# Convolution and index-selected attention layer followed by product-key expert retrieval

A Trainium2 kernel in raw Bass, and a series of changes to it. Each change is traced through the code, then its result is given.

The kernel runs one layer on 256 tokens of width 2048: index scores pick 64 keys per token for a 16-head causal attention, a gated 31-tap convolution runs beside it, and a product-key expert stage follows the output projection. Weights pass through a four-slot `ring` in units of 2048 columns, and PE counts each used unit in `w_used`. For each head pair `hp` PE runs `qk`, `logits`, `turn` and `values`, ACT copies q and k, takes the exponentials and copies the turned probabilities to `pT`, and DVE runs `softmax_in` and `heads_out`. The pairs are pipelined, so `values(hp - 1)` follows `logits(hp)` on PE, and `ps[6]` and `pT` have one buffer each. Counting semaphores such as `turned`, `pt_copied`, `pv_done` and `att_done` order the engines.

## The inputs

The reference program's inputs, by name, type and shape:

~~~text
x: float32 [1, 256, 2048]
w_in: float32 [1, 2048, 6224]
w_out: float32 [1, 2048, 2048]
b_out: float32 [1, 2048]
dw_w: float32 [1, 31, 1024]
dw_b: float32 [1, 1024]
conv_ln_g: float32 [1, 1024]
conv_ln_b: float32 [1, 1024]
rel_bias: float32 [32, 16]
ln1_g: float32 [1, 2048]
ln1_b: float32 [1, 2048]
peer_wq: float32 [1, 2048, 2048]
peer_sub_keys: float32 [1, 8, 2, 128, 128]
peer_u: float32 [1, 16384, 2048]
peer_v: float32 [1, 16384, 2048]
ln2_g: float32 [1, 2048]
ln2_b: float32 [1, 2048]
~~~

## The kernel

This version passes the check below. Parts that the changes do not touch are left out, as marked.

~~~python
from contextlib import ExitStack
import concourse.bass as bass
import numpy as np
from concourse import mybir
F32 = mybir.dt.float32
I32 = mybir.dt.int32
U32 = mybir.dt.uint32
ALU = mybir.AluOpType
ACT = mybir.ActivationFunctionType
AX = mybir.AxisListType
P = 128
D = 2048
S = 256
TI = S // P
KC = D // P
DC = D // 2
CC = DC // P
TAPS = 31
HD = 64
NH = 16
NSEL = 64
BUCKETS = 32
MAX_DIST = 128
PH = 8
PK = 128
TOP = 16
SLOTS = PH * TOP
EPS = 1e-5
ALPHA = 2.0 ** 0.25
NEG = -1.0e30
FILL = -1.0e37
TAKEN = -3.0e38
UNIT = 2048
RING = 4
U_IDX, U_GLU, U_V, U_QK, U_OUT, U_WQ, U_END = 0, 8, 24, 32, 48, 64, 80
KWCOL = P + NH
SKEW = S + P - 1
G = 4
RG = 2
GROUPS = SLOTS // G
def layer(nc, xT, x_tok, w_stream, w_kw, w_sub, conv_p, cln, bucket1h, rel_bias,
          b_out, ln1_col, ln_rows, u_tab, v_tab, out):
    with ExitStack() as ctx:
        def sb(name, shape, dt=F32):
            return ctx.enter_context(nc.sbuf_tensor(name, shape, dt))
        def sem(name):
            return ctx.enter_context(nc.semaphore(name))
        psum = ctx.enter_context(nc.psum_tensor("psum", [P, 8, 512], F32))
        ps = [psum[:, i, :] for i in range(8)]
        def span(i):
            return slice(0, S) if i else slice(S, S + P)
        region = sb("region", [P, 2 * RG * G * D])
        place = [0]
        def part(cols):
            place[0] += cols
            assert place[0] <= 2 * RG * G * D
            return region[:, place[0] - cols:place[0]]
        scratch = sb("scratch", [P, 6560])
        at = {"attention": 0, "peer": 0}
        def tmp(half, cols):
            at[half] += cols
            assert at[half] <= 6560
            return scratch[:, at[half] - cols:at[half]]
        x_cols = part(KC * S)
        xT_sb = x_cols.rearrange("p (c t) -> p c t", c=KC)
        ring = [part(UNIT) for _ in range(RING)]
        bias = part(NH * S).rearrange("p (h s) -> p h s", h=NH)
        v_sb = part(TI * DC).rearrange("p (b c) -> p b c", b=TI)
        att = part(TI * DC).rearrange("p (i c) -> p i c", i=TI)
        cat_cols = part(2 * CC * S)
        catT = cat_cols.rearrange("p (c t) -> p c t", c=2 * CC)
        skew = cat_cols.rearrange("p (h s) -> p h s", h=NH)
        conv_cols = part(CC * S)
# ... lines 74 to 79 left out
        u_ring = [region[:, k * D:(k + 1) * D] for k in range(RG * G)]
        v_ring = [region[:, (RG * G + k) * D:(RG * G + k + 1) * D] for k in range(RG * G)]
        x1 = sb("x1", [P, TI, D])
        rows = sb("ln_rows_sb", [P, 2, D])
        ident = sb("ident", [P, P])
        ident_a = sb("ident_alpha", [P, P])
        flip = sb("flip", [P, P])
        mean_w = sb("mean_w", [P, P])
        ones_row = sb("ones_row", [1, P])
        iota_i = sb("iota_i", [P, TI * TOP * TOP], I32)
        iota_f = sb("iota_f", [P, TI * TOP * TOP])
        onehot = sb("onehot", [BUCKETS, SKEW])
        relb = sb("relb", [BUCKETS, NH])
        dist_row = sb("dist_row", [NH, SKEW])
        conv_sb = sb("conv_sb", [P, CC * (TAPS + 1)])
        conv_c = sb("conv_c", [P, TAPS + 1])
        cln_sb = sb("cln_sb", [P, 2 * CC])
        ln1c = sb("ln1c", [P, 2 * KC])
        eps = sb("eps", [P, 1])
        kidxT = sb("kidxT", [P, S])
        widx = sb("widx", [P, TI * NH])
        qidx = [tmp("attention", S) for k in range(2)]
        rel = [tmp("attention", 2 * (S + P)).rearrange("p (j s) -> p j s", j=2) for k in range(2)]
        acc = [tmp("attention", P), tmp("attention", S)]
        acc_b = [tmp("attention", P), tmp("attention", S)]
        best8 = [sb("best8_0", [P, 8]), sb("best8_1", [P, 8])]
        mask = [tmp("attention", P), tmp("attention", S)]
        sig = [tmp("attention", S) for k in range(2)]
        cbuf = tmp("attention", TAPS - 1 + S)
        cacc = tmp("attention", S)
        rstd_c = tmp("attention", S)
        qT = tmp("attention", S)
        kT = tmp("attention", S)
        lg = [tmp("attention", 2 * P).rearrange("p (j s) -> p j s", j=2), tmp("attention", 2 * S).rearrange("p (j s) -> p j s", j=2)]
        mx = sb("mx", [P, 4])
        nm = sb("nm", [P, 4])
        rsum = [sb(f"rsum{k}", [P, 4]) for k in range(2)]
        rinv = sb("rinv", [P, 4])
        pT = [tmp("attention", 2 * P), tmp("attention", 4 * P)]
        stats = sb("stats", [P, TI * 4, 6])
        mv = sb("mv", [P, TI, 2])
        sd = sb("sd", [P, TI])
        rstd = sb("rstd", [P, TI])
        qc = [tmp("peer", S) for k in range(2)]
        sw = [tmp("peer", TI * PK).rearrange("p (i k) -> p i k", i=TI) for k in range(2)]
        sw2 = tmp("peer", TI * PK).rearrange("p (i k) -> p i k", i=TI)
        val = [sb(f"val{c}", [P, TI, TOP]) for c in range(2)]
        idx = [sb(f"idx{c}", [P, TI, TOP], U32) for c in range(2)]
        idxf = [sb(f"idxf{c}", [P, TI, TOP]) for c in range(2)]
        cand = tmp("peer", TI * TOP * TOP).rearrange("p (i k) -> p i k", i=TI)
        cand2 = tmp("peer", TI * TOP * TOP).rearrange("p (i k) -> p i k", i=TI)
        pos = sb("pos", [P, TI, TOP], U32)
        posp = [sb(f"posp{c}", [P, TI * TOP], U32) for c in range(2)]
        posf = [sb(f"posf{c}", [P, TI * TOP]) for c in range(2)]
        pick = [sb(f"pick{c}", [P, TI * TOP]) for c in range(2)]
        hit = [tmp("peer", TI * TOP * TOP).rearrange("p (r j) -> p r j", j=TOP) for c in range(2)]
        gate = sb("gate", [P, TI, SLOTS])
        gsum = sb("gsum", [P, TI * PH])
# ... lines 138 to 141 left out
        gel = [sb(f"gel{k}", [P, G]) for k in range(RG)]
        diag = [tmp("peer", G * P).rearrange("p (j t) -> p j t", j=G) for k in range(RG)]
        row_scratch = nc.dram_tensor("dist_rows", (NH, SKEW), F32, kind="Internal").ap()
        x_in, kw_in, small_in, row_in, sub_in, b_in, row2_in = (
# ... lines 146 to 148 left out
        out_done = sem("out_done")
        pool_const = sem("pool_const")
        causal = sem("causal")
        dve_step = sem("dve_step")
        w_used = sem("w_used")
        kw_done, kw_copied = sem("kw_done"), sem("kw_copied")
        qidx_copied, score_done, relu_done, idx_added = (sem(n) for n in ("qidx_copied", "score_done", "relu_done", "idx_added"))
        row_done, row_copied, flip_done, bias_copied = (sem(n) for n in ("row_done", "row_copied", "flip_done", "bias_copied"))
        iota_done = sem("iota_done")
# ... lines 158 to 162 left out
        qk_copied, logit_done, logit_read, max_done, exp_done = (
            sem(n) for n in ("qk_copied", "logit_done", "logit_read", "max_done", "exp_done"))
        turned, pt_copied, pv_done, att_done = sem("turned"), sem("pt_copied"), sem("pv_done"), sem("att_done")
        att_turned, att_copied, mix_read = sem("att_turned"), sem("att_copied"), sem("mix_read")
        var1, sd1, xn_done, xn_turned, x1T_done, x1_done = (
# ... lines 168 to 175 left out
        passed = {e: sem(f"passed_{e}") for e in ("pe", "act", "dve", "pool")}
        block = ctx.enter_context(nc.Block())
        @block.sync
        def _(sp):
# ... lines 180 to 193 left out
        def _(pool):
# ... lines 195 to 199 left out
            pool.memset(eps[:, :], EPS)
            pool.iota(iota_i[:, :].rearrange("p (r j) -> p r j", j=TOP), [[0, TI * TOP], [1, TOP]], channel_multiplier=0).then_inc(pool_const, 1)
            pool.wait_ge(pool_const, 1)
            pool.affine_select(out=ident[:, :], in_=ident[:, :], compare_op=ALU.not_equal, fill=1.0,
                               base=0, pattern=[[-1, P]], channel_multiplier=1)
            pool.affine_select(out=ident_a[:, :], in_=ident_a[:, :], compare_op=ALU.not_equal, fill=ALPHA,
                               base=0, pattern=[[-1, P]], channel_multiplier=1)
            pool.affine_select(out=flip[:, :], in_=flip[:, :], compare_op=ALU.not_equal, fill=1.0,
                               base=-(P - 1), pattern=[[1, P]], channel_multiplier=1).then_inc(pool_const, 1)
            pool.wait_ge(w_used, 2)
            pool.dma_start(x1[:, :, :], x_tok.rearrange("(i p) d -> p i d", p=P)).then_inc(row_in, 16)
# ... lines 211 to 213 left out
            for i in range(TI):
                pool.wait_ge(scored, i + 1)
                pool.affine_select(out=acc[i][:, :], in_=acc[i][:, :], compare_op=ALU.is_ge, fill=FILL,
                                   base=i * P, pattern=[[-1, (i + 1) * P]], channel_multiplier=1).then_inc(causal, 1)
            for i in range(TI):
# ... lines 219 to 227 left out
            for i in range(TI):
                with pool.Fori(0, GROUPS // RG) as r:
                    for k in range(RG):
                        g = r * RG + (k + i * GROUPS)
                        pool.wait_ge(dots_done, g + 1)
                        pool.wait_ge(y_done, g + 1)
                        pool.sem_inc(passed["pool"], 1)
                        pool.tensor_copy(eslot[k][:, :], eid[:, i, bass.ds((r * RG + k) * G, G)]).then_inc(eslot_done, 1)
                        pool.wait_ge(eslot_done, g + 1)
                        pool.sem_inc(passed["pool"], 1)
                        for tab, dst, land in ((u_tab, u_ring, u_in), (v_tab, v_ring, v_in)):
                            for j in range(G):
# ... lines 240 to 244 left out
        def _(pe):
            def unit_in(u, k):
                pe.wait_ge(w_in[k], (u - k) * (16 // RING) + 16)
            def project(u, k, dst, cols):
                unit_in(u, k)
                w = ring[k].rearrange("p (c n) -> p c n", c=KC)
                for c in range(KC):
                    last = pe.matmul(dst, w[:, c, :], cols[:, c, :], start=c == 0, stop=c == KC - 1)
                last.then_inc(w_used, 1)
            pe.wait_ge(small_in, 16 * 6)
            pe.matmul(ps[7][0:NH, 0:SKEW], relb[:, :], onehot[:, :], start=True, stop=True).then_inc(row_done, 1)
            pe.wait_ge(x_in, 64)
            pe.wait_ge(kw_in, 16)
            for c in range(KC):
                pe.matmul(ps[0][:, 0:S], kw[:, c, 0:P], xT_sb[:, c, :], start=c == 0, stop=c == KC - 1)
            for i in range(TI):
                for c in range(KC):
                    last = pe.matmul(ps[1][:, i * NH:(i + 1) * NH], xT_sb[:, c, i * P:(i + 1) * P], kw[:, c, P:KWCOL],
                                     start=c == 0, stop=c == KC - 1)
            last.then_inc(kw_done, 1)
            pe.wait_ge(kw_copied, 2)
            def index_scores(u, k):
                pe.wait_ge(qidx_copied, u + 3)
                pe.wait_ge(relu_done, u + 1)
                for i in range(TI):
                    for j in range(2):
                        n = (i + 1) * P
                        last = pe.matmul(ps[2 + 2 * j + k % 2][:, span(i)],
                                         qidx[k % 2][j * HD:(j + 1) * HD, i * P:(i + 1) * P],
                                         kidxT[j * HD:(j + 1) * HD, 0:n], start=True, stop=True)
                last.then_inc(score_done, 1)
            with pe.Fori(0, CC // RING) as r:
                for k in range(RING):
                    u = r * RING + k
                    pe.wait_ge(qidx_copied, u + 1)
                    project(u, k, ps[k % 2][:, 0:S], xT_sb)
                    if k:
                        index_scores(u - 1, k - 1)
                index_scores(r * RING + (RING - 1), RING - 1)
            pe.wait_ge(skew_in, 16)
            pe.wait_ge(pool_const, 2)
            for n in range(8):
                pe.wait_ge(bias_copied, max(n - 1, 0))
                pe.matmul(ps[6 + n % 2][:, :], flip[:, :], cat_cols[:, n * 512:(n + 1) * 512],
                          start=True, stop=True).then_inc(flip_done, 1)
            pe.wait_ge(relu_done, CC + 2)
            with pe.Fori(0, CC // 2) as r:
                for k in range(2):
                    pe.wait_ge(glu_done, r * 2 + (k + 1))
                    for part_ in range(2):
                        s = 2 * k + part_
                        project(r * RING + (U_GLU + s), s, ps[s][:, 0:S], xT_sb)
            pe.wait_ge(bias_copied, 8)
            for n in range(2):
                for q in range(RING):
                    unit_in(U_V + n * RING + q, q)
                    w = ring[q].rearrange("p (c n) -> p c n", c=4)
                    for c in range(4):
                        for i in range(TI):
                            last = pe.matmul(ps[4 + 2 * n + i][:, :], xT_sb[:, 4 * q + c, i * P:(i + 1) * P], w[:, c, :],
                                             start=q + c == 0, stop=q + c == 6)
                    last.then_inc(w_used, 1)
            pe.wait_ge(conv_done, CC)
            pe.wait_ge(v_copied, 4)
            for c in range(CC):
                last = pe.matmul(ps[7][:, 0:S], mean_w[:, :], convT[:, c, :], start=c == 0, stop=c == CC - 1)
            last.then_inc(mean_done, 1)
            def qk(hp, k):
                pe.wait_ge(qk_copied, hp * 2)
                project(hp * 2 + U_QK, 2 * k, ps[0][:, 0:S], xT_sb)
                project(hp * 2 + (U_QK + 1), 2 * k + 1, ps[1][:, 0:S], xT_sb)
            def logits(hp):
                pe.wait_ge(qk_copied, hp * 2 + 2)
                pe.wait_ge(logit_read, hp)
                for i in range(TI):
                    n = (i + 1) * P
                    for j in range(2):
                        last = pe.matmul(ps[2 + j][:, span(i)], qT[j * HD:(j + 1) * HD, i * P:(i + 1) * P],
                                         kT[j * HD:(j + 1) * HD, 0:n], start=True, stop=True)
                last.then_inc(logit_done, 1)
            def turn(hp):
                pe.wait_ge(exp_done, hp * 4 + 4)
                for i in range(TI):
                    for j in range(2):
                        for b in range(i + 1):
                            last = pe.transpose(ps[4 + i][:, (j * (i + 1) + b) * P:(j * (i + 1) + b + 1) * P],
                                                lg[i][:, j, b * P:(b + 1) * P], ident[:, :])
                last.then_inc(turned, 1)
            def values(hp):
                pe.wait_ge(pt_copied, hp * 2 + 2)
                pe.wait_ge(att_done, hp)
                for i in range(TI):
                    for j in range(2):
                        for b in range(i + 1):
                            last = pe.matmul(ps[6][:, (2 * i + j) * HD:(2 * i + j + 1) * HD],
                                             pT[i][:, (j * (i + 1) + b) * P:(j * (i + 1) + b + 1) * P],
                                             v_sb[:, b, bass.ds(hp * P + j * HD, HD)], start=b == 0, stop=b == i)
                last.then_inc(pv_done, 1)
            pe.wait_ge(glu_done, CC + 2)
            qk(0, 0)
            logits(0)
            pe.wait_ge(squared, 1)
            for c in range(CC):
                last = pe.matmul(ps[7][:, 0:S], mean_w[:, :], sq_cols[:, c * S:(c + 1) * S], start=c == 0, stop=c == CC - 1)
            last.then_inc(var_done, 1)
            with pe.Fori(0, 3) as r:
                for k in range(2):
                    hp = r * 2 + (k + 1)
                    qk(hp, 1 - k)
                    turn(hp - 1)
                    logits(hp)
                    values(hp - 1)
            qk(7, 1)
            turn(6)
            logits(7)
            values(6)
            turn(7)
            values(7)
            pe.wait_ge(att_done, CC)
            for m in range(4):
                for c in range(2):
                    for i in range(TI):
                        last = pe.transpose(ps[2 + m][:, (2 * c + i) * P:(2 * c + i + 1) * P],
                                            att[:, i, (2 * m + c) * P:(2 * m + c + 1) * P], ident[:, :])
                last.then_inc(att_turned, 1)
            pe.wait_ge(b_in, 16)
            for n in range(4):
                bank = 6 if n % 2 else 0
                pe.wait_ge(mix_read, max(n - 1, 0) * TI)
                for i in range(TI):
                    pe.matmul(ps[bank + i][:, :], ones_row[:, :], b_row[:, n * 512:(n + 1) * 512], start=True, stop=False)
                for q in range(RING):
                    unit_in(U_OUT + n * RING + q, q)
                    if n == 0 and q == 0:
                        pe.wait_ge(conv_out, CC)
                    if n == 0 and q == 2:
                        pe.wait_ge(att_copied, 4)
                    w = ring[q].rearrange("p (c n) -> p c n", c=4)
                    for c in range(4):
                        for i in range(TI):
                            last = pe.matmul(ps[bank + i][:, :], catT[:, 4 * q + c, i * P:(i + 1) * P], w[:, c, :],
                                             start=False, stop=q + c == 6)
                    last.then_inc(w_used, 1)
# ... lines 388 to 395 left out
            def key_scores(u, k):
                pe.wait_ge(qc_copied, u + 3)
                pe.wait_ge(key_copied, u + 1)
                for i in range(TI):
                    last = pe.matmul(ps[2 + k % 2][:, i * PK:(i + 1) * PK], qc[k % 2][:, i * P:(i + 1) * P],
                                     sub[:, bass.ds(u * PK, PK)], start=True, stop=True)
                last.then_inc(key_done, 1)
# ... lines 403 to 431 left out
        def _(act):
            act.dma_start(relb[:, :], rel_bias).then_inc(small_in, 16)
            act.dma_start(onehot[:, :], bucket1h).then_inc(small_in, 16)
            act.dma_start(conv_sb[:, :], conv_p).then_inc(small_in, 16)
            act.dma_start(cln_sb[:, :], cln).then_inc(small_in, 16)
            act.dma_start(ln1c[:, 0:KC], ln1_col[0]).then_inc(small_in, 16)
            act.dma_start(ln1c[:, KC:2 * KC], ln1_col[1]).then_inc(small_in, 16)
            act.sem_inc(qidx_copied, 2)
            act.sem_inc(relu_done, 2)
            act.sem_inc(qc_copied, 2)
            act.sem_inc(key_copied, 2)
            act.wait_ge(row_done, 1)
            act.activation(dist_row[:, :], ps[7][0:NH, 0:SKEW], ACT.Copy).then_inc(row_copied, 1)
            act.wait_ge(row_copied, 1)
            act.dma_start(row_scratch, dist_row[:, :]).then_inc(row_out, 16)
            act.wait_ge(row_out, 16)
            act.dma_start(skew, bass.AP(tensor=row_scratch.tensor, offset=0, ap=[[1, P], [SKEW, NH], [1, S]])).then_inc(skew_in, 16)
            act.wait_ge(kw_done, 1)
            act.activation(kidxT[:, :], ps[0][:, 0:S], ACT.Copy).then_inc(kw_copied, 1)
            act.activation(widx[:, :], ps[1][:, 0:TI * NH], ACT.Copy).then_inc(kw_copied, 1)
            def relu(u):
                b = u % 2
                act.wait_ge(score_done, u + 1)
                if u >= 2:
                    act.wait_ge(idx_added, u - 1)
                for j in range(2):
                    last = act.activation(rel[b][:, j, :], ps[2 + 2 * j + b][:, 0:S + P], ACT.Relu)
                last.then_inc(relu_done, 1)
            for u in range(CC):
                act.wait_ge(w_used, U_IDX + u + 1)
                if u >= 2:
                    act.wait_ge(score_done, u - 1)
                act.activation(qidx[u % 2][:, :], ps[u % 2][:, 0:S], ACT.Copy).then_inc(qidx_copied, 1)
                if u % RING:
                    relu(u - 1)
                if u % RING == RING - 1:
                    relu(u)
            for n in range(8):
                act.wait_ge(flip_done, n + 1)
                act.activation(bias[:, 2 * n:2 * n + 2, :].rearrange("p h s -> p (h s)"), ps[6 + n % 2][:, :], ACT.Copy).then_inc(bias_copied, 1)
            for c in range(CC):
                act.wait_ge(w_used, U_GLU + 2 * c + 2)
                if c >= 2:
                    act.wait_ge(glu_done, c - 1 + 2)
                act.activation(sig[c % 2][:, :], ps[2 * (c % 2) + 1][:, 0:S], ACT.Sigmoid).then_inc(sig_done, 1)
            for n in range(2):
                act.wait_ge(w_used, U_V + RING * (n + 1))
                for i in range(TI):
                    act.activation(v_sb[:, i, n * 512:(n + 1) * 512], ps[4 + 2 * n + i][:, :], ACT.Copy).then_inc(v_copied, 1)
            act.wait_ge(centred, 1)
            act.activation(sq_cols, conv_cols, ACT.Square).then_inc(squared, 1)
            def qk_copy(hp):
                act.wait_ge(w_used, hp * 2 + (U_QK + 1))
                act.wait_ge(logit_done, hp)
                act.activation(qT[:, :], ps[0][:, 0:S], ACT.Copy, scale=HD ** -0.5).then_inc(qk_copied, 1)
                act.wait_ge(w_used, hp * 2 + (U_QK + 2))
                act.activation(kT[:, :], ps[1][:, 0:S], ACT.Copy).then_inc(qk_copied, 1)
            def exps(hp, b):
                act.wait_ge(max_done, hp + 1)
                for i in range(TI):
                    for j in range(2):
                        a = 2 * i + j
                        act.activation(lg[i][:, j, :], lg[i][:, j, :], ACT.Exp, bias=nm[:, a:a + 1],
                                       accum_out=rsum[b][:, a:a + 1]).then_inc(exp_done, 1)
            def pt_copy(hp):
                act.wait_ge(turned, hp + 1)
                act.wait_ge(pv_done, hp)
                act.activation(pT[0][:, :], ps[4][:, 0:2 * P], ACT.Copy).then_inc(pt_copied, 1)
                act.activation(pT[1][:, :], ps[5][:, :], ACT.Copy).then_inc(pt_copied, 1)
            qk_copy(0)
            exps(0, 0)
            act.wait_ge(var_done, 1)
            act.activation(rstd_c[:, :], ps[7][:, 0:S], ACT.Sqrt, bias=eps[:, :]).then_inc(sd_done, 1)
            act.wait_ge(normed, 1)
            for c in range(CC):
                act.activation(catT[:, c, :], convT[:, c, :], ACT.Silu, scale=cln_sb[:, c:c + 1],
                               bias=cln_sb[:, CC + c:CC + c + 1]).then_inc(conv_out, 1)
            with act.Fori(0, 3) as r:
                for k in range(2):
                    hp = r * 2 + (k + 1)
                    qk_copy(hp)
                    pt_copy(hp - 1)
                    exps(hp, 1 - k)
            qk_copy(7)
            pt_copy(6)
            exps(7, 1)
            pt_copy(7)
            for m in range(4):
                act.wait_ge(att_turned, m + 1)
# ... lines 521 to 529 left out
            def key_copy(u):
                act.wait_ge(key_done, u + 1)
                if u >= 2:
                    act.wait_ge(key_used, u - 1)
                act.activation(sw[u % 2][:, :, :].rearrange("p i k -> p (i k)"), ps[2 + u % 2][:, 0:TI * PK], ACT.Copy).then_inc(key_copied, 1)
# ... lines 535 to 545 left out
            def gelus(first, last, i):
                with act.Fori(first, last) as r:
                    for k in range(RG):
                        act.wait_ge(dots_done, r * RG + (k + i * GROUPS + 1 + RG))
                        act.activation(gel[k][:, :], dots[k][:, :], ACT.Gelu).then_inc(gelu_done, 1)
            def sd_rows(i):
                act.wait_ge(var2, i + 1)
                act.activation(sd[:, i:i + 1], mv[:, i, 1:2], ACT.Sqrt, bias=eps[:, :]).then_inc(sd2, 1)
            gelus(0, GROUPS // RG, 0)
            gelus(0, 2, 1)
            sd_rows(0)
            gelus(2, GROUPS // RG, 1)
            sd_rows(1)
        @block.vector
        def _(dve):
            steps = [0]
            def link(ins):
                steps[0] += 1
                ins.then_inc(dve_step, 1)
                dve.wait_ge(dve_step, steps[0])
            dve.sem_inc(glu_done, 2)
            dve.sem_inc(dots_done, RG)
            dve.sem_inc(y_done, RG)
            dve.memset(cbuf[:, :], 0.0)
            for i in range(TI):
                dve.memset(acc[i][:, :], 0.0)
            dve.wait_ge(pool_const, 1)
            link(dve.tensor_copy(iota_f[:, :], iota_i[:, :]))
            dve.wait_ge(kw_copied, 2)
            for u in range(CC):
                dve.wait_ge(relu_done, 2 + u + 1)
                for j in range(2):
                    for i in range(TI):
                        h = i * NH + 2 * u + j
                        last = dve.scalar_tensor_tensor(out=acc[i][:, :], in0=rel[u % 2][:, j, span(i)], scalar=widx[:, h:h + 1],
                                                        in1=acc[i][:, :], op0=ALU.mult, op1=ALU.add)
                    if j == 0:
                        link(last)
                last.then_inc(idx_added, 1)
                dve.wait_ge(idx_added, u + 1)
            for i in range(TI):
                dve.sem_inc(scored, 1)
            dve.wait_ge(causal, TI)
            a, b = acc, acc_b
            for n in range(NSEL // 8):
                for i in range(TI):
                    last = dve.max(best8[i][:, :], a[i][:, :])
                link(last)
                for i in range(TI):
                    last = dve.match_replace(b[i][:, :], best8[i][:, :], a[i][:, :], TAKEN)
                link(last)
                a, b = b, a
            for i in range(TI):
                dve.tensor_scalar(mask[i][:, :], a[i][:, :], TAKEN / 2, NEG, ALU.is_gt, ALU.mult).then_inc(masked, 1)
            dve.wait_ge(small_in, 16 * 6)
            for c in range(CC):
                dve.wait_ge(sig_done, c + 1)
                dve.tensor_copy(conv_c[:, :], conv_sb[:, c * (TAPS + 1):(c + 1) * (TAPS + 1)])
                dve.tensor_tensor(cbuf[:, TAPS - 1:], ps[2 * (c % 2)][:, 0:S], sig[c % 2][:, :], ALU.mult).then_inc(glu_done, 1)
                dve.wait_ge(glu_done, c + 3)
                link(dve.tensor_scalar(cacc[:, :], cbuf[:, 0:S], conv_c[:, 0:1], conv_c[:, TAPS:TAPS + 1], ALU.mult, ALU.add))
                for t in range(1, TAPS - 1):
                    link(dve.scalar_tensor_tensor(out=cacc[:, :], in0=cbuf[:, t:t + S], scalar=conv_c[:, t:t + 1],
                                                  in1=cacc[:, :], op0=ALU.mult, op1=ALU.add))
                dve.scalar_tensor_tensor(out=convT[:, c, :], in0=cbuf[:, TAPS - 1:], scalar=conv_c[:, TAPS - 1:TAPS],
                                         in1=cacc[:, :], op0=ALU.mult, op1=ALU.add).then_inc(conv_done, 1)
                dve.wait_ge(conv_done, c + 1)
            dve.wait_ge(mean_done, 1)
            for c in range(CC):
                last = dve.tensor_tensor(convT[:, c, :], convT[:, c, :], ps[7][:, 0:S], ALU.subtract)
            last.then_inc(centred, 1)
            def softmax_in(hp):
                dve.wait_ge(logit_done, hp + 1)
                for i in range(TI):
                    last = dve.tensor_tensor(lg[i][:, :, :], psum[:, 2:4, span(i)],
                                             bias[:, 2 * hp:2 * hp + 2, P - i * P:S], ALU.add)
                last.then_inc(logit_read, 1)
                dve.wait_ge(logit_read, hp + 1)
                for i in range(TI):
                    for j in range(2):
                        last = dve.tensor_tensor_reduce(lg[i][:, j, :], lg[i][:, j, :], mask[i][:, :], 1.0, -3.4e38,
                                                        ALU.add, ALU.max, mx[:, 2 * i + j:2 * i + j + 1])
                link(last)
                dve.tensor_scalar(nm[:, :], mx[:, :], -1.0, None, ALU.mult).then_inc(max_done, 1)
            def heads_out(hp):
                dve.wait_ge(pv_done, hp + 1)
                link(dve.reciprocal(rinv[:, :], rsum[hp % 2][:, :]))
                dve.tensor_tensor(att[:, :, hp * P:(hp + 1) * P].rearrange("p i (j d) -> p i j d", j=2),
                                  ps[6][:, 0:4 * HD].rearrange("p (i j d) -> p i j d", i=2, j=2),
                                  rinv[:, :].rearrange("p (i j o) -> p i j o", i=2, o=1).to_broadcast([P, 2, 2, HD]),
                                  ALU.mult).then_inc(att_done, 1)
            dve.wait_ge(bias_copied, 8)
            dve.wait_ge(causal, 2 * TI)
            softmax_in(0)
            dve.wait_ge(sd_done, 1)
            link(dve.reciprocal(cacc[:, :], rstd_c[:, :]))
            dve.wait_ge(squared, 1)
            for c in range(CC):
                last = dve.tensor_tensor(convT[:, c, :], convT[:, c, :], cacc[:, :], ALU.mult)
            last.then_inc(normed, 1)
            for hp in range(1, CC):
                softmax_in(hp)
                heads_out(hp - 1)
            heads_out(CC - 1)
            dve.wait_ge(row_in, 16 * 3)
            for n in range(4):
                dve.wait_ge(w_used, U_OUT + RING * (n + 1))
                for i in range(TI):
                    x_n = x1[:, i, n * 512:(n + 1) * 512]
                    dve.scalar_tensor_tensor(out=x_n, in0=x_n, scalar=ALPHA, in1=ps[(6 if n % 2 else 0) + i][:, :],
                                             op0=ALU.mult, op1=ALU.add).then_inc(mix_read, 1)
                dve.wait_ge(mix_read, TI * (n + 1))
# ... lines 658 to 671 left out
            for i in range(TI):
                dve.tensor_tensor(x1[:, i, :], x1[:, i, :], rows[:, 1, :], ALU.add).then_inc(x1_done, 1)
            def top16(vals, ids, src, tmp):
                for i in range(TI):
                    last = dve.max(vals(i)[:, 0:8], src[:, i, :])
                link(last)
                for i in range(TI):
                    dve.max_index(ids[:, i, 0:8], vals(i)[:, 0:8], src[:, i, :])
                    last = dve.match_replace(tmp[:, i, :], vals(i)[:, 0:8], src[:, i, :], TAKEN)
                link(last)
                for i in range(TI):
                    last = dve.max(vals(i)[:, 8:16], tmp[:, i, :])
                link(last)
                for i in range(TI):
                    last = dve.max_index(ids[:, i, 8:16], vals(i)[:, 8:16], tmp[:, i, :])
                return last
            iota_v = iota_f[:, :].rearrange("p (r j) -> p r j", j=TOP)
            for u in range(2 * PH):
# ... lines 690 to 719 left out
                link(dve.scalar_tensor_tensor(out=eid[:, :, h * TOP:(h + 1) * TOP], in0=pick[0][:, :].rearrange("p (i r) -> p i r", i=TI),
                                              scalar=float(PK), in1=pick[1][:, :].rearrange("p (i r) -> p i r", i=TI),
                                              op0=ALU.mult, op1=ALU.add))
            dve.sem_inc(picked, 1)
            gate_v = gate[:, :, :].rearrange("p i (h r) -> p (i h) r", h=PH)
            link(dve.tensor_copy(gsum[:, :], gate_v[:, :, 0]))
# ... lines 726 to 768 left out
def _bucket_onehot():
    half = BUCKETS // 2
    d = np.maximum(S - 1 - np.arange(SKEW), 0)
    large = half + (np.log(np.maximum(d, 1).astype(np.float32) / np.float32(half))
                    / np.float32(np.log(MAX_DIST / half)) * np.float32(BUCKETS - half)).astype(np.int32)
    b = np.where(d < half, d, np.minimum(large, BUCKETS - 1))
    return (np.arange(BUCKETS)[:, None] == b[None, :]).astype(np.float32)
def kernel(x, w_in, w_out, b_out, dw_w, dw_b, conv_ln_g, conv_ln_b, rel_bias,
           ln1_g, ln1_b, peer_wq, peer_sub_keys, peer_u, peer_v, ln2_g, ln2_b):
    import concourse.bacc as _bacc
    from concourse.bass_utils import run_bass_kernel_spmd as _run
    def tiles(w):
        return np.asarray(w).reshape(KC, P, -1, P).transpose(2, 1, 0, 3).reshape(-1, P, UNIT)
    def strips(w):
        return np.asarray(w).reshape(4, 4, P, -1, 512).transpose(3, 0, 2, 1, 4).reshape(-1, P, UNIT)
    def pair(a, b):
        return np.stack([tiles(a), tiles(b)], 1).reshape(-1, P, UNIT)
    def cols(v, n):
        return np.asarray(v).reshape(n, P).T
    w = np.asarray(w_in)[0]
    c_q, c_k, c_v, c_qi, c_ki, c_wi = 2 * DC, 3 * DC, 4 * DC, 5 * DC, 6 * DC, 6 * DC + HD
    stream = np.concatenate([tiles(w[:, c_qi:c_ki]), pair(w[:, 0:DC], w[:, DC:2 * DC]), strips(w[:, c_v:c_qi]),
                             pair(w[:, c_q:c_k], w[:, c_k:c_v]), strips(np.asarray(w_out)[0]), tiles(np.asarray(peer_wq)[0])])
# ... lines 792 to 813 left out
    for name, a in ins.items():
        a = np.ascontiguousarray(a)
        arrays[f"in_{name}"] = a
        args[name] = nc.dram_tensor(f"in_{name}", a.shape, mybir.dt.from_np(a.dtype), kind="ExternalInput").ap()
    args["out"] = nc.dram_tensor("out_dram", (S, D), F32, kind="ExternalOutput").ap()
    layer(nc, **args)
    r = _run(nc, [arrays], core_ids=[0])
    return r.results[0]["out_dram"].reshape(1, S, D)
~~~

## The check

Each version is built for the chip and then run in the instruction-level simulator with its race detector on. The run must end, and the outputs must be finite and agree with the reference within bounds. A version can fail by a data race (a PSUM bank conflict among them), a semaphore race, a deadlock, NaN or inf, wrong values, a read of memory that it has not written, or a refusal by the build. The simulator fills memory that was never written with NaN and refuses most reads of bytes that still belong to an earlier tile.

## Change 1, to the kernel above

~~~diff
--- before.py
+++ after.py
@@ -332,7 +332,7 @@
                 last.then_inc(turned, 1)
             def values(hp):
                 pe.wait_ge(pt_copied, hp * 2 + 2)
-                pe.wait_ge(att_done, hp)
+                pe.wait_ge(att_done, hp + 1)
                 for i in range(TI):
                     for j in range(2):
                         for b in range(i + 1):
@@ -360,7 +360,7 @@
             values(6)
             turn(7)
             values(7)
-            pe.wait_ge(att_done, CC)
+            pe.wait_ge(att_done, CC + 1)
             for m in range(4):
                 for c in range(2):
                     for i in range(TI):
@@ -495,7 +495,7 @@
                                        accum_out=rsum[b][:, a:a + 1]).then_inc(exp_done, 1)
             def pt_copy(hp):
                 act.wait_ge(turned, hp + 1)
-                act.wait_ge(pv_done, hp)
+                act.wait_ge(pv_done, hp + 1)
                 act.activation(pT[0][:, :], ps[4][:, 0:2 * P], ACT.Copy).then_inc(pt_copied, 1)
                 act.activation(pT[1][:, :], ps[5][:, :], ACT.Copy).then_inc(pt_copied, 1)
             qk_copy(0)
@@ -566,6 +566,8 @@
             dve.sem_inc(glu_done, 2)
             dve.sem_inc(dots_done, RG)
             dve.sem_inc(y_done, RG)
+            dve.sem_inc(att_done, 1)
+            dve.sem_inc(pv_done, 1)
             dve.memset(cbuf[:, :], 0.0)
             for i in range(TI):
                 dve.memset(acc[i][:, :], 0.0)
~~~

The change has DVE add one to `att_done` and `pv_done` at its start and raises by one the waits on them in `values`, in `pt_copy` and before the `att` transposes. Two things are to be checked: whether `heads_out(hp)` reads `ps[6]` only after `values(hp)` has finished, and whether `values(hp)` overwrites `ps[6]` only after `heads_out(hp - 1)` has read it.

`heads_out(hp)` keeps `dve.wait_ge(pv_done, hp + 1)`. `pv_done` now receives one from `dve.sem_inc(pv_done, 1)` and one from the last matmul of each `values`. For `hp = 0` the wait asks for 1, which DVE has supplied itself. The last wait on PE that DVE passes before this call is in `softmax_in(1)`: `logit_done` at 2, posted by `logits(1)`. PE's loop body runs `logits(hp)` and then `values(hp - 1)`, so `values(0)` comes after `logits(1)`, and no line places it before `heads_out(0)`.

The other direction is counted correctly. `values(hp)` asks `att_done` for `hp + 1`: one from DVE's start and `hp` from `heads_out(0)` to `heads_out(hp - 1)`.

DVE's `tensor_tensor` in `heads_out(0)` can therefore read `ps[6]` while the matmuls of `values(0)` write it. Two engines then use one PSUM bank on the same partitions, which the hardware does not arbitrate, and `att` can take sums that are not complete.

Verdict: it fails with a data race.

Result: the version failed with a data race.

~~~text
PsumBankConflict: PSUM bank conflict (core 0): DVE READ(psum) and the earlier PE WRITE(psum) both use PSUM bank 6, partitions 0-31, and nothing orders them: the earlier instruction is PE instruction #637 and engine DVE is only synchronized with PE instructions through #631. Two engines may not access one 2048-byte PSUM bank within the same 32-partition quadrant at the same time, reads included and whether or not their bytes overlap (here partitions 0-127 on PE and 0-127 on DVE): the bank is one single-ported RAM per partition and the hardware does not arbitrate. On trn2 the NEFF runs to completion and NRT reports TRAINIUM_NC_ERROR_TYPE_PSUM_COLLISION (NRT_EXEC_COMPLETED_WITH_ERR, code 1004), a colliding read can return corrupted data and a colliding Activation or DVE write is mostly dropped; measured for every pairing of a PE write, an Activation read or write and a DVE read or write in one block, clean across quadrants and across banks. Order the two with a semaphore wait, or put them on different banks. (neuron-cc's scheduler fences such pairs, in a pass concourse does not run; Tile serializes the accesses to each PSUM bank.)
[cut]
~~~

## Change 2, to the kernel above

~~~diff
--- before.py
+++ after.py
@@ -282,7 +282,6 @@
                         index_scores(u - 1, k - 1)
                 index_scores(r * RING + (RING - 1), RING - 1)
             pe.wait_ge(skew_in, 16)
-            pe.wait_ge(pool_const, 2)
             for n in range(8):
                 pe.wait_ge(bias_copied, max(n - 1, 0))
                 pe.matmul(ps[6 + n % 2][:, :], flip[:, :], cat_cols[:, n * 512:(n + 1) * 512],
@@ -332,7 +331,7 @@
                 last.then_inc(turned, 1)
             def values(hp):
                 pe.wait_ge(pt_copied, hp * 2 + 2)
-                pe.wait_ge(att_done, hp)
+                pe.wait_ge(att_done, hp + 1)
                 for i in range(TI):
                     for j in range(2):
                         for b in range(i + 1):
@@ -360,7 +359,7 @@
             values(6)
             turn(7)
             values(7)
-            pe.wait_ge(att_done, CC)
+            pe.wait_ge(att_done, CC + 1)
             for m in range(4):
                 for c in range(2):
                     for i in range(TI):
@@ -495,7 +494,7 @@
                                        accum_out=rsum[b][:, a:a + 1]).then_inc(exp_done, 1)
             def pt_copy(hp):
                 act.wait_ge(turned, hp + 1)
-                act.wait_ge(pv_done, hp)
+                act.wait_ge(pv_done, hp + 1)
                 act.activation(pT[0][:, :], ps[4][:, 0:2 * P], ACT.Copy).then_inc(pt_copied, 1)
                 act.activation(pT[1][:, :], ps[5][:, :], ACT.Copy).then_inc(pt_copied, 1)
             qk_copy(0)
@@ -566,6 +565,8 @@
             dve.sem_inc(glu_done, 2)
             dve.sem_inc(dots_done, RG)
             dve.sem_inc(y_done, RG)
+            dve.sem_inc(att_done, 1)
+            dve.sem_inc(pv_done, 1)
             dve.memset(cbuf[:, :], 0.0)
             for i in range(TI):
                 dve.memset(acc[i][:, :], 0.0)
@@ -628,7 +629,7 @@
                 link(last)
                 dve.tensor_scalar(nm[:, :], mx[:, :], -1.0, None, ALU.mult).then_inc(max_done, 1)
             def heads_out(hp):
-                dve.wait_ge(pv_done, hp + 1)
+                dve.wait_ge(pv_done, hp + 2)
                 link(dve.reciprocal(rinv[:, :], rsum[hp % 2][:, :]))
                 dve.tensor_tensor(att[:, :, hp * P:(hp + 1) * P].rearrange("p i (j d) -> p i j d", j=2),
                                   ps[6][:, 0:4 * HD].rearrange("p (i j d) -> p i j d", i=2, j=2),
~~~

The change starts `att_done` and `pv_done` one higher from DVE, raises every wait on them by one, and removes PE's `pool_const` wait before the `flip` matmuls. Two things are to be checked: whether each raised wait still stands for the same finished `values` or `heads_out`, and whether `flip` is completely written by Pool before PE's first matmul reads it.

`pv_done` holds one from DVE's start plus one per finished `values`. `hp + 2` in `heads_out(hp)` thus needs `values(0)` to `values(hp)`, and `hp + 1` in `pt_copy(hp)` needs those up to `hp - 1`. For `att_done`, `hp + 1` in `values(hp)` needs `hp` finished `heads_out`, and `CC + 1` = 9 needs all eight. Each raised wait keeps its meaning.

Pool's `iota` raises `pool_const` to 1; the later `affine_select` that puts the ones into `flip` raises it to 2. Right before the `flip` matmuls PE passes `skew_in` and then `bias_copied` at 0. `skew_in` comes from a DMA that ACT issues after PE's own `row_done`. Earlier, `relu_done` leads through ACT's wait on `idx_added` to DVE, and DVE had waited for `pool_const` at 1 only.

PE is so ordered behind the `iota`, not behind the write of `flip`. The first matmul with `flip[:, :]` as stationary operand can load it before its ones are in place.

Verdict: it fails with a data race.

Result: the version failed with a data race.

~~~text
RaceCondition: Single-core race (core 0)
READ(flip) without proper synchronization with prior op WRITE(flip) which is Pool instruction #15, but this READ is only synchronized with Pool instructions through #12.
Prior Instruction I-127 :  PL TensorScalarAffineSelect out=[dt.float32@flip_set:[[128, 128], [1, 128]]] in=[R[Pool_val_1065353216_128], dt.float32@flip_set:[[128, 128], [1, 128]]] base=-127 pattern=[[1, 128]] channel_multiplier=1 compare_op=AluOpType.not_equal fill_value=nan  update:S[pool_const]++1
Current Instruction I-511 :  PE Matmult wait:S[bias_copied]>=0 out=[dt.float32@psum_set+3072:[[4096, 128], [1, 512]]] in=[dt.float32@region_set+20480:[[32768, 128], [1, 512]], dt.float32@flip_set:[[128, 128], [1, 128]]] start_tensor_calc=True stop_tensor_calc=True tile_size=(128, 128) tile_position=(0, 0)  update:S[flip_done]++1
~~~

## Change 3, to the kernel above

~~~diff
--- before.py
+++ after.py
@@ -332,7 +332,7 @@
                 last.then_inc(turned, 1)
             def values(hp):
                 pe.wait_ge(pt_copied, hp * 2 + 2)
-                pe.wait_ge(att_done, hp)
+                pe.wait_ge(att_done, hp + 1)
                 for i in range(TI):
                     for j in range(2):
                         for b in range(i + 1):
@@ -360,7 +360,7 @@
             values(6)
             turn(7)
             values(7)
-            pe.wait_ge(att_done, CC)
+            pe.wait_ge(att_done, CC + 1)
             for m in range(4):
                 for c in range(2):
                     for i in range(TI):
@@ -495,7 +495,7 @@
                                        accum_out=rsum[b][:, a:a + 1]).then_inc(exp_done, 1)
             def pt_copy(hp):
                 act.wait_ge(turned, hp + 1)
-                act.wait_ge(pv_done, hp)
+                act.wait_ge(pv_done, hp + 1)
                 act.activation(pT[0][:, :], ps[4][:, 0:2 * P], ACT.Copy).then_inc(pt_copied, 1)
                 act.activation(pT[1][:, :], ps[5][:, :], ACT.Copy).then_inc(pt_copied, 1)
             qk_copy(0)
@@ -566,6 +566,8 @@
             dve.sem_inc(glu_done, 2)
             dve.sem_inc(dots_done, RG)
             dve.sem_inc(y_done, RG)
+            dve.sem_inc(att_done, 1)
+            dve.sem_inc(pv_done, 1)
             dve.memset(cbuf[:, :], 0.0)
             for i in range(TI):
                 dve.memset(acc[i][:, :], 0.0)
@@ -628,7 +630,7 @@
                 link(last)
                 dve.tensor_scalar(nm[:, :], mx[:, :], -1.0, None, ALU.mult).then_inc(max_done, 1)
             def heads_out(hp):
-                dve.wait_ge(pv_done, hp + 1)
+                dve.wait_ge(pv_done, hp + 2)
                 link(dve.reciprocal(rinv[:, :], rsum[hp % 2][:, :]))
                 dve.tensor_tensor(att[:, :, hp * P:(hp + 1) * P].rearrange("p i (j d) -> p i j d", j=2),
                                   ps[6][:, 0:4 * HD].rearrange("p (i j d) -> p i j d", i=2, j=2),
~~~

The change has DVE add one to `att_done` and `pv_done` at its start and raises by one the waits on them in `values`, `pt_copy`, `heads_out` and before the `att` transposes. Two things are to be checked: whether DVE's increment of `pv_done` is ordered before PE's own, and whether each raised wait stands for the same finished `values` or `heads_out` as before.

`dve.sem_inc(pv_done, 1)` stands at the head of DVE's stream, behind four other increments and no wait. PE's first own increment is on the last matmul of `values(0)`. On PE that follows `logits(1)`, which waits for `logit_read` at 1. DVE posts that count in `softmax_in(0)`, behind its waits on `pool_const`, `relu_done` and `causal`. DVE's one is therefore in the count before PE adds to it.

`pv_done` is 1 plus the finished `values`. `heads_out(hp)` asks for `hp + 2`, so `values(hp)` has finished. `pt_copy(hp)` asks for `hp + 1`, so `values(hp - 1)` has finished, and `pt_copy(0)` finds its 1 already there.

`att_done` is 1 plus the finished `heads_out`. `values(hp)` asks for `hp + 1`, so `heads_out(hp - 1)` has read `ps[6]`, and `values(0)` passes on DVE's start. Eight `heads_out` calls bring the count to 9, which is `CC + 1`, and only then do the transposes read `att`. Every threshold is reached and stands for the same event.

Verdict: it passes the check.

Result: the version passed the check.

## Change 4, to the kernel above

~~~diff
--- before.py
+++ after.py
@@ -360,7 +360,7 @@
             values(6)
             turn(7)
             values(7)
-            pe.wait_ge(att_done, CC)
+            pe.wait_ge(att_done, CC + 1)
             for m in range(4):
                 for c in range(2):
                     for i in range(TI):
~~~

The change raises PE's wait on `att_done` before the transposes of `att` from `CC` to `CC + 1`. Two things are to be checked: whether the increments that `att_done` receives reach the count that PE now waits for, and whether that wait lets the transposes read `att` only after `heads_out(CC - 1)` has written it.

`att_done` is raised by the `tensor_tensor` that ends `heads_out`, once per call. DVE calls it seven times in `for hp in range(1, CC)` and once more as `heads_out(CC - 1)`. DVE's opening lines pre-increment `glu_done`, `dots_done` and `y_done`, not `att_done`. `CC` is 1024 / 128 = 8, so the count ends at 8 while PE waits for 9.

A count of 8 already means that `heads_out(7)` has written `att`. At 9 the transposes are held past that event, and none of them is issued.

The other engines then stop as well. ACT waits for `att_turned` at 1, which the held transposes post. DVE has no `heads_out` left and waits for `w_used` at `U_OUT + RING * (n + 1)`, 52 for `n = 0`. PE has counted 8 + 16 + 8 + 16 = 48 units so far, and the next four are `U_OUT` units behind its own wait. PE needs an increment that nobody has left to give.

Verdict: it deadlocks.

Result: the version deadlocked.

~~~text
DeadlockException: Deadlock detected!
simulate(): machine quiescent with 61 timeline(s) still parked — deadlock:
  core 0 I-1034: parked on DeviceAcquire { device: Engine { engine: PE, component: WAIT_STAGE }, role: OTHER, parts: DeviceParts { mask: 65535, mode: 0 } }
  core 0 I-1034: parked on SemWait { wait: SyncWait { sync_type: semaphore, id: 150, ant_name: Some("att_done"), wait_mode: sem_ge_imm, wait_value: Some(9), wait_reg: None }, receive_overhead_ns: 29 }
  core 0 I-1035: parked on DeviceAcquire { device: Engine { engine: PE, component: WAIT_STAGE }, role: OTHER, parts: DeviceParts { mask: 65535, mode: 0 } }
  core 0 I-1036: parked on DeviceAcquire { device: Engine { engine: PE, component: WAIT_STAGE }, role: OTHER, parts: DeviceParts { mask: 65535, mode: 0 } }
[cut]
~~~

## Change 5, on top of change 3

~~~diff
--- before.py
+++ after.py
@@ -495,7 +495,7 @@
                                        accum_out=rsum[b][:, a:a + 1]).then_inc(exp_done, 1)
             def pt_copy(hp):
                 act.wait_ge(turned, hp + 1)
-                act.wait_ge(pv_done, hp + 1)
+                act.wait_ge(pv_done, hp)
                 act.activation(pT[0][:, :], ps[4][:, 0:2 * P], ACT.Copy).then_inc(pt_copied, 1)
                 act.activation(pT[1][:, :], ps[5][:, :], ACT.Copy).then_inc(pt_copied, 1)
             qk_copy(0)
~~~

The change lowers the `pv_done` wait in `pt_copy` from `hp + 1` to `hp`, while DVE's initial increment of `pv_done` stays. Two things are to be checked: whether the waits in `pt_copy(hp)` place its writes to `pT` after `values(hp - 1)` has read it, and whether `heads_out(hp)` still reads `ps[6]` only after `values(hp)` has finished.

`pv_done` holds DVE's one plus one per finished `values`, so asking for `hp` in `pt_copy(hp)` covers only `values` up to `hp - 2`. The line before it, `act.wait_ge(turned, hp + 1)`, asks for the last transpose of `turn(hp)`. On PE each loop body ends with `values(hp - 1)`, and `turn(hp)` comes in the next body, or for `turn(6)` after the loop; at the end `values(6)` stands before `turn(7)`. The Trainium skill's page "PSUM — Partial Sum Buffer" states that matmuls start and complete in program order, and a transpose is a matmul. `turned` at `hp + 1` thus means that `values(hp - 1)` is done with `pT`, and `pt_copy(0)` has no earlier reader.

`heads_out(hp)` still asks for `hp + 2`. Less DVE's one, that is `hp + 1` finished `values`, the last being `values(hp)`, whose increment sits on its last matmul. `heads_out(0)` asks for 2, which DVE's start alone does not give. A lower threshold holds ACT no longer than in the version it starts from, so the pipeline still advances.

Verdict: it passes the check.

Result: the version passed the check.

## Change 6, to the kernel above

~~~diff
--- before.py
+++ after.py
@@ -495,7 +495,7 @@
                                        accum_out=rsum[b][:, a:a + 1]).then_inc(exp_done, 1)
             def pt_copy(hp):
                 act.wait_ge(turned, hp + 1)
-                act.wait_ge(pv_done, hp)
+                act.wait_ge(pv_done, hp + 1)
                 act.activation(pT[0][:, :], ps[4][:, 0:2 * P], ACT.Copy).then_inc(pt_copied, 1)
                 act.activation(pT[1][:, :], ps[5][:, :], ACT.Copy).then_inc(pt_copied, 1)
             qk_copy(0)
~~~

The change raises the `pv_done` wait in `pt_copy` from `hp` to `hp + 1`. Two things are to be checked: whether `values` can bring `pv_done` to the count that `pt_copy(hp)` waits for before that call has run, and whether `pt_copied` reaches the count that `values(hp)` waits for on PE.

`pv_done` starts at 0 and is raised by the last matmul of each `values`. `pt_copy(0)` now asks for 1, the end of `values(0)`. `values(0)` begins on PE with `pe.wait_ge(pt_copied, hp * 2 + 2)`, which asks for 2.

`pt_copied` gets one from each of the two copies in `pt_copy`, and both stand behind the `pv_done` wait in the same call. `pt_copy(0)` is the first call, so `pt_copied` is 0 when PE asks for 2.

Both engines do arrive there. PE passes `qk(1)`, `turn(0)` and `logits(1)` on counts from `qk_copy(0)`, `exps(0, 0)`, `qk_copy(1)` and `softmax_in(0)`, all of which precede the two waits. ACT finds `turned` at 1 and then holds for `pv_done`, 0 against 1. PE holds for `pt_copied`, 0 against 2. ACT's queue is in order, so the copies cannot pass the wait. DVE ends `softmax_in(1)` and holds in `heads_out(0)` for `pv_done` at 1 too. ACT waits for PE and PE waits for ACT.

Verdict: it deadlocks.

Result: the version deadlocked.

~~~text
DeadlockException: Deadlock detected!
simulate(): machine quiescent with 19 timeline(s) still parked — deadlock:
  core 0 I-154: parked on SemWait { wait: SyncWait { sync_type: semaphore, id: 159, ant_name: Some("x1_done"), wait_mode: sem_ge_imm, wait_value: Some(2), wait_reg: None }, receive_overhead_ns: 8 }
  core 0 I-1691: parked on SemWait { wait: SyncWait { sync_type: semaphore, id: 149, ant_name: Some("pv_done"), wait_mode: sem_ge_reg, wait_value: None, wait_reg: Some("Activation_tmp_1676") }, receive_overhead_ns: 8 }
  core 0 I-1692: parked on DeviceAcquire { device: Engine { engine: Activation, component: WAIT_STAGE }, role: OTHER, parts: DeviceParts { mask: 65535, mode: 0 } }
[cut]
~~~

## Change 7, to the kernel above

~~~diff
--- before.py
+++ after.py
@@ -319,7 +319,7 @@
                 for i in range(TI):
                     n = (i + 1) * P
                     for j in range(2):
-                        last = pe.matmul(ps[2 + j][:, span(i)], qT[j * HD:(j + 1) * HD, i * P:(i + 1) * P],
+                        last = pe.matmul(ps[2 + i][:, j * n:(j + 1) * n], qT[j * HD:(j + 1) * HD, i * P:(i + 1) * P],
                                          kT[j * HD:(j + 1) * HD, 0:n], start=True, stop=True)
                 last.then_inc(logit_done, 1)
             def turn(hp):
@@ -341,6 +341,7 @@
                                              v_sb[:, b, bass.ds(hp * P + j * HD, HD)], start=b == 0, stop=b == i)
                 last.then_inc(pv_done, 1)
             pe.wait_ge(glu_done, CC + 2)
+            pe.wait_ge(pool_const, 2)
             qk(0, 0)
             logits(0)
             pe.wait_ge(squared, 1)
~~~

The change makes `logits` write both heads of token block `i` side by side in `ps[2 + i]` and adds a PE wait for `pool_const` at 2 before `qk(0, 0)`. Two things are to be checked: whether Pool's increments let the added wait complete, and whether the banks and columns that `softmax_in` reads are those that `logits` writes for the same head and block.

Pool raises `pool_const` to 1 on `iota` and to 2 on the `affine_select` of `flip`, waiting between them only for its own 1. PE has already waited for 2 before the `flip` matmuls, so the added line passes.

`logits` now puts block 0's heads into `ps[2]`, columns 0 to 127 and 128 to 255, and block 1's into `ps[3]`, columns 0 to 255 and 256 to 511. `softmax_in` reads `psum[:, 2:4, span(i)]`, one bank per head: columns 256 to 383 for block 0, 0 to 255 for block 1. The layouts disagree, so DVE would take wrong logits.

That read waits for `logit_done`, and PE goes wrong before posting it. For `i = 0` the operands of `j = 0` and `j = 1` start at partitions 0 and 64, two row tiles of the array. The Trainium skill's page "TensorE: Matmul & The Clock Gate" states that matmuls in distinct row groups run concurrently. Both write `ps[2]` on all 128 partitions with no wait between them, so `logits(0)` collides within one bank.

Verdict: it fails with a data race.

Result: the version failed with a data race.

~~~text
PsumBankConflict: PSUM bank conflict (core 0): PE WRITE(psum) and the earlier PE WRITE(psum) both use PSUM bank 2, partitions 0-31, and nothing orders them: the earlier instruction is PE instruction #578 and engine PE is only synchronized with PE instructions through #577. PSUM collision: two Tensor Engine matmuls from different row tiles (stationary operands at SBUF partitions 0 and 64, tiling mode 64x128) write the same PSUM bank quadrant (partitions 0-127 and 0-127) without ordering. The PE array runs different row tiles of one tiling mode concurrently; on trn2 this is NRT error 1004 (PSUM_COLLISION) at 4 or more fp32 columns per matmul and silently wrong sums at 1-2 columns. Order the two with a semaphore wait, or put them on different banks. (neuron-cc's scheduler fences such pairs, in a pass concourse does not run; Tile serializes the accesses to each PSUM bank.)
[cut]
~~~
